# A change to a kernel

A Trainium2 kernel in raw Bass. Each change is traced through the code before it is run; then its result is given, and at the end why.

## The inputs

From the reference program:

~~~python
D_MODEL = 1024
BATCH = 1
SEQ = 512
DEPTH = 1
D_MIX = D_MODEL
D_REC = D_MIX // 2
D_ATT = D_MIX - D_REC
N_LRU_BLOCKS = 8
LRU_BLOCK = D_REC // N_LRU_BLOCKS
LRU_C = 8.0
CONV_WIDTH = 4
HEAD_DIM = 64
N_HEADS = D_ATT // HEAD_DIM
DILATED_PATTERNS = ((128, 1), (512, 4), (2048, 16))
ROPE_THETA = 10000.0
NORM_EPS = 1e-6
NEG_INF = -1e30
D_IN_PROJ = 2 * D_REC + 4 * D_ATT
SPLIT_IDX = (D_REC, 2 * D_REC, 2 * D_REC + D_ATT, 2 * D_REC + 2 * D_ATT, 2 * D_REC + 3 * D_ATT)
DEPTH_2 = 2
GRID_W = 64
CTX_LEN = 256
Q_BLOCK = 128
EPS = 1e-6
N_MOD = 6
A_HEADS = D_MODEL // 256
A_VDIM = 2 * HEAD_DIM
B_HEADS = D_MODEL // 128
B_KV_HEADS = B_HEADS // 4
B_GROUP = B_HEADS // B_KV_HEADS
A_Q = A_HEADS * 2 * HEAD_DIM
A_K = A_HEADS * 2 * HEAD_DIM
A_V = A_HEADS * A_VDIM
B_Q = B_HEADS * HEAD_DIM
B_K = B_KV_HEADS * HEAD_DIM
B_V = B_KV_HEADS * HEAD_DIM
EVEN_SPLITS = [A_Q, A_Q + A_K, A_Q + A_K + A_V, A_Q + A_K + A_V + B_Q, A_Q + A_K + A_V + B_Q + B_K]
MLA_NOPE = 64
def setup_inputs(seed=0):
    out = dict(first_inputs(seed))
    for name, value in second_inputs(seed + 1).items():
        if name != "x":
            out[name + "_2"] = value
    return out
def setup_inputs(seed=0):
    import zlib
    import numpy as np
    out = dict(_drawn_inputs(seed))
    spreads = {}
    factors = {'conv_b': 4.05,
     'b_rg_a': 8.0,
     'b_rg_x': 8.0,
     'b_ada_2': 4.578,
     'norm_mix_2': 3.808,
     'a_qk_norm_2': 6.244,
     'diff_lambda_2': 4.528,
     'a_subln_2': 2.972,
     'b_qk_norm_2': 8.0,
     'mla_q_norm_2': 8.0,
     'mla_kv_norm_2': 5.1,
     'mla_qk_norm_2': 8.0}
    for name, (base, spread) in spreads.items():
        noise = np.random.default_rng([zlib.crc32(name.encode()), seed]).standard_normal(out[name].shape)
        drawn = base * np.exp(spread * noise) if base else spread * noise
        out[name] = __import__('jax').numpy.asarray(drawn.astype(out[name].dtype))
    for name, factor in factors.items():
        out[name] = (out[name] * factor).astype(out[name].dtype)
    return out
~~~

## The kernel

This version passes the check below. Parts that the changes do not touch are left out, as marked.

~~~python
from contextlib import ExitStack
import numpy as np
import concourse.bass as bass
from concourse import mybir
ALU = mybir.AluOpType
ACT = mybir.ActivationFunctionType
F32 = mybir.dt.float32
FR = mybir.dt.float32r
I32 = mybir.dt.int32
U32 = mybir.dt.uint32
AX = mybir.AxisListType.X
D = 1024
# ... lines 13 to 33 left out
def perm(k):
    return slice(512 * (k // 4) + k % 4, 512 * (k // 4) + 512, 4)
def constants():
    ident = np.eye(128, dtype=np.float32)
# ... lines 38 to 57 left out
    return {"k_ident": ident, "k_mask": mask.astype(np.float32), "k_sel": sel.reshape(128, 384), "k_inv": inv,
# ... lines 59 to 63 left out
        self.sems, self.n, self.found, self.bank = {}, {}, {}, {}
# ... lines 65 to 68 left out
    def up(self, name, *key, by=1):
        n = self.n[name] = self.n.get(name, 0) + by
        self.found[(name, *key)] = n
        return self.sem(name), by
# ... lines 73 to 81 left out
    def up(self, name, *key, by=1):
        return self.c.up(name, *key, by=by)
    def read(self, *label):
        return self.c.sem(f"read{self.c.bank[label][0]}"), 1
    def bank_of(self, label):
        return self.c.bank[label][0]
    def wait_ge(self, name, *key):
        if name == "read":
            b, v = self.c.bank[key]
            name = f"read{b}"
        elif name == "full":
            name = f"full{self.c.bank[key][0]}"
            v = self.c.value(name, key)
        else:
            v = self.c.value(name, key)
        if self.seen.get(name, 0) < v:
            self.e.wait_ge(self.c.sem(name), v)
            self.seen[name] = v
# ... lines 100 to 102 left out
    def fill(self, b, *label):
        n = self.n.get(b, 0)
        if n and self.e.seen.get(f"read{b}", 0) < n:
            self.e.e.wait_ge(self.c.sem(f"read{b}"), n)
            self.e.seen[f"read{b}"] = n
        self.n[b] = n + 1
        self.c.bank[label] = (b, n + 1)
        return b
    def full(self, *label):
        return self.e.up(f"full{self.c.bank[label][0]}", *label)
def program(nc, T, out, known):
    ctx = ExitStack()
    with ctx:
        C = Counts(nc, ctx, known)
        v, s, g, pe, sp = nc.vector, nc.scalar, nc.gpsimd, nc.tensor, nc.sync
        V, S, G, P, Q = (Engine("V", v, C), Engine("S", s, C), Engine("G", g, C), Engine("P", pe, C),
                         Engine("Q", sp, C))
        K = Banks(P, C)
        arena = nc.sbuf_tensor("AR", [128, 207 * 256], F32)
        AR = arena.__enter__()
# ... lines 123 to 152 left out
        def bank(b):
            return PS[:, b, :]
# ... lines 155 to 168 left out
        M = Region(52, 11)
        XN0, H0, F0 = 63 * 256, 87 * 256, 111 * 256
# ... lines 171 to 174 left out
        XN6 = AR[:, XN0:XN0 + 24 * 256].rearrange("p (j d) -> p j d", j=6)
# ... lines 176 to 184 left out
        def st(n):
            a = stats[:, st_at[0]:st_at[0] + n]
            st_at[0] += n
            assert st_at[0] <= 480
            return a
        ident, sel, mask, inv = M.take(128), M.take(384), M.take(512), M.take(32)
        gq_at = M.at
# ... lines 192 to 203 left out
        cos_at = M.at
        cosb, sinb = M.take(128).rearrange("p (j f) -> p j f", j=4), M.take(128).rearrange("p (j f) -> p j f", j=4)
        lamc = M.take(8)
        tok = M.take(4)
        M.take(8)
        assert M.at == 4096 + 11184 and M.at + 512 + 336 == XN0
# ... lines 210 to 328 left out
        def rstd_mem(tag, n, tmp=None):
            tmp = st(3 * n) if tmp is None else tmp
# ... lines 331 to 363 left out
                e.wait_ge("full", "adab", l, j, ada_groups(l, j)[-1][0], 1)
# ... lines 365 to 368 left out
        def sp_bias(l, j):
# ... lines 370 to 376 left out
                Q.wait_ge("full", "adab", *BIAS_ROW[n - 1], ada_groups(*BIAS_ROW[n - 1])[-1][0], 1)
# ... lines 378 to 382 left out
            if Mm == 2:
                src = src.broadcast_to([2, 1024])
# ... lines 385 to 397 left out
        def pe_ada_end(l, j, b, b2=None):
# ... lines 399 to 407 left out
            else:
                for hf, b_ in enumerate((b, b2)):
                    K.fill(b_, "adat", l, j, hf)
                    for k in range(4 * hf, 4 * hf + 4):
                        m = pe.transpose(bank(b_)[:, 128 * (k % 4):128 * (k % 4) + 128],
                                         row_mem(l, j)[:, perm(k) if j > 2 else slice(128 * k, 128 * k + 128)], ident)
# ... lines 414 to 427 left out
        def dve_ada_end(l, j):
# ... lines 429 to 458 left out
            v.tensor_tensor(MC[j][:, :, 0:Mm], MC[j][:, :, 0:Mm], bcol_.unsqueeze(2).broadcast_to([128, 8, Mm]), ALU.add)\
# ... lines 460 to 491 left out
        NORM = {"n1": (X, XN6, 4, 0, -1, (0, 1)), "nc": (CX, XN6[:, 4:6, :], 2, 4, 0, (0, 1)),
                "ne": (X, XN6, 4, 0, 0, (0, 1)), "m0": (XALL, XN6, 6, 0, 0, (3, 4)),
                "m1": (XALL, XN6, 4, 0, 1, (3, 4))}
        HTP = {"n1": [(0, 4, 0)], "nc": [(4, 2, 1)], "ne": [(0, 4, 0)], "m0": [(0, 4, 0), (4, 2, 1)],
               "m1": [(0, 4, 0)]}
        def norm_mem(tag):
            SSQ[tag] = st(NORM[tag][2])
# ... lines 499 to 545 left out
        def pe_hT(tag, behind=None, chunks=(0, 8)):
            n = chunks[0] * len(HTP[tag])
            xn_wait(P, tag)
            for c in range(*chunks):
                for pi, (j0, nj, m_) in enumerate(HTP[tag]):
# ... lines 551 to 553 left out
                    for j in range(nj):
                        m = pe.transpose(bank(b)[:, 128 * j:128 * j + 128],
                                         XN6[:, j0 + j, perm(c) if tag in ("m0", "m1") else
                                             slice(128 * c, 128 * c + 128)], ident)
# ... lines 558 to 682 left out
        class Attn:
            def __init__(self, tag, units, Pb, Pt, masked=False, fill=(), fills=None, Rb=None):
                self.tag, self.units, self.Pb, self.Pt, self.masked = tag, units, Pb, Pt, masked
                self.Rb = Rb
                self.mx, self.den, self.rd = st(16), st(8), st(8)
# ... lines 688 to 740 left out
        def pe_turn_p(A, i, behind=None):
# ... lines 742 to 750 left out
            for k in range(A.units[i]["nk"] // 128):
                m = pe.transpose(psf[:, a + 128 * k:a + 128 * k + 128], pc[:, 128 * k:128 * k + 128], ident)
            if behind is not None:
                k = A.units[i]["nk"] // 128
                m = pe.transpose(psf[:, a + 128 * k:a + 128 * k + 128], behind, ident)
            m.then_inc(*K.full("tr", A.tag, i))
        def pe_attn(A, fill=None):
# ... lines 758 to 795 left out
        def act_attn(A, fill=None):
# ... lines 797 to 844 left out
        def dve_attn(A, fill=None):
# ... lines 846 to 887 left out
        def pool_pairs(A, fill=None):
            n = len(A.units)
            for step in range(n + 4):
# ... lines 891 to 904 left out
                if i % 2 and 0 <= i < n:
# ... lines 906 to 910 left out
                    g.tensor_copy(A.Rb[i // 2 % 2].rearrange("p (r f) -> p r f", r=2),
                                  A.rd[:, (i - 1) % 8:(i - 1) % 8 + 2].unsqueeze(2).broadcast_to([128, 2, 64]))\
# ... lines 913 to 917 left out
        def pe_pairs(A, fill=None):
# ... lines 919 to 949 left out
        def act_pairs(A, fill=None):
# ... lines 951 to 965 left out
        def dve_pairs(A, fill=None):
# ... lines 967 to 1010 left out
            V.wait_ge("read", "adab", 1, 2, ada_groups(1, 2)[0][0], 1)
# ... lines 1012 to 1039 left out
        def sp_loads_c():
            sp.dma_start(ident, T["k_ident"]).then_inc(*Q.up("dc", "x", by=16))
# ... lines 1042 to 1049 left out
        def sp_loads_late():
# ... lines 1051 to 1062 left out
            sp.dma_start(tok, T["k_tok"]).then_inc(*Q.up("d1", "x", by=16))
# ... lines 1064 to 1069 left out
        sa8, sa16, s16 = st(8), st(16), st(16)
# ... lines 1071 to 1080 left out
        def pe_colc():
            P.wait_ge("dc", "x")
            K.fill(7, "colc")
            pe.transpose(bank(7)[:, 0:24], rowsc, ident[0:24, 0:24]).then_inc(*K.full("colc"))
        def pe_cols():
            P.wait_ge("d0", "x")
            K.fill(7, "col")
            pe.transpose(bank(7)[:, 0:NROWS - 24], rows, ident[0:NROWS - 24, 0:NROWS - 24]).then_inc(*K.full("col"))
# ... lines 1089 to 1091 left out
        def pe_bcols():
            P.wait_ge("d2", "x")
            K.fill(5, "bcol")
            pe.transpose(bank(5)[:, 0:48], brows, ident[0:48, 0:48]).then_inc(*K.full("bcol"))
            K.fill(4, "pcol")
            for k in range(8):
                m = pe.transpose(bank(4)[:, 6 * k:6 * k + 6], prows[:, perm(k)], ident[0:6, 0:6])
# ... lines 1099 to 1130 left out
        stg = [AR[:, XN0 + 1024 * i:XN0 + 1024 * i + 1024] for i in range(2)]
        norm_mem("n1")
        pcol = st(4)
        ang, kk, rr_ = (AR[:, XN0 + 2048 + 128 * i:XN0 + 2176 + 128 * i].rearrange("p (j f) -> p j f", j=4)
                        for i in range(3))
        e4, d4, s2_, pl, nba, nbx, sp8, nsp8 = (st(4) for _ in range(8))
        A1, A2, A3, A4, A5 = (AR[:, XN0 + o:XN0 + o + 512] for o in (2560, 3072, 3584, 4096, 4608))
        YT = [A2, A3]
        def pe_pos():
            P.wait_ge("pos", 0)
            K.fill(6, "pos")
            pe.transpose(bank(6)[:, 0:4], pos_f, ident[0:4, 0:4]).then_inc(*K.full("pos"))
# ... lines 1143 to 1335 left out
        def dve_rope(n, j):
# ... lines 1337 to 1340 left out
            cb = cosb[:, j, :].unsqueeze(1).broadcast_to([128, 8, 32])
            sb = sinb[:, j, :].unsqueeze(1).broadcast_to([128, 8, 32])
# ... lines 1343 to 1355 left out
        def pe_qk_turn(n, j):
            b = K.fill(6 + j % 2, "qk", n, j)
            P.wait_ge("rope", n, j)
            for c in range(4):
                m = pe.transpose(bank(b)[:, 128 * c:128 * c + 128], stg[j % 2][:, 128 * c:128 * c + 128], ident)
# ... lines 1361 to 1438 left out
        def dve_s16():
            v.tensor_tensor(S16, ident[:, 0:16], ident[:, 32:48], ALU.add).then_inc(*V.up("s16"))
            for k in (64, 96):
                V.wait_ge("s16")
                v.tensor_tensor(S16, S16, ident[:, k:k + 16], ALU.add).then_inc(*V.up("s16", k))
# ... lines 1444 to 1486 left out
        ones, ssa, ssb, ssm, ssm2 = st(2), st(4), st(4), st(8), st(4)
# ... lines 1488 to 1567 left out
        def pe_ybT():
            P.wait_ge("yb", "n", 3)
            for c in range(4):
                b = K.fill(4 + c % 2, "ybT", c)
                for j in range(4):
                    m = pe.transpose(bank(b)[:, 128 * j:128 * j + 128], OO[:, j, 128 * c:128 * c + 128], ident)
# ... lines 1574 to 1654 left out
        TBL = AR[:, XN0 + 4096:XN0 + 6144].rearrange("p (s j c f) -> p s j c f", s=4, j=4, c=2)
        gq4 = gq.rearrange("p (s f) -> p s f", s=4)
        STG = []
        for i in range(2):
            o_ = XN0 + 2048 * i
# ... lines 1660 to 1664 left out
        def dve_tables():
# ... lines 1666 to 1671 left out
            for i in range(4):
                v.tensor_tensor(TBL[:, i, :, 0, :], gv[:, :, 0, :], gq4[:, i, :].unsqueeze(1).broadcast_to([128, 4, 64]),
                                ALU.mult).then_inc(*V.up("tbl", "c", i))
                gs = gq4[:, i, :].rearrange("p (r h f) -> p r h f", r=2, h=2)
                for r in range(2):
                    for hf in range(2):
                        o_ = 32 * r + 16 * hf
                        v.tensor_tensor(TBL[:, i, :, 1, o_:o_ + 16], gv[:, :, 1, o_:o_ + 16],
                                        gs[:, r, 1 - hf, :].unsqueeze(1).broadcast_to([128, 4, 16]), ALU.mult)\
                            .then_inc(*V.up("tbl", i))
        def dve_swap_mul(dst, src, tab, nh, q_, name, *key):
# ... lines 1683 to 1685 left out
            for r in range(2):
                for e_ in range(2):
                    t = v.tensor_tensor(dv[:, :, r, e_, :], sv[:, :, r, 1 - e_, :],
                                        tv_[:, r, e_, :].unsqueeze(1).broadcast_to([128, nh, q_]), ALU.mult)
# ... lines 1690 to 1788 left out
        def pe_even():
            for n, ev in enumerate(EVEN):
                pe_even_first() if ev == ("first",) else pe_even_mm(*ev)
                for kind, *ij in BEHIND.get(n, ()):
                    if kind == "ht":
# ... lines 1794 to 1797 left out
                        for c in range(4 if i < 4 else 2):
                            m = pe.transpose(bank(b)[:, 128 * c:128 * c + 128], UH[k % 3][:, 128 * c:128 * c + 128], ident)
# ... lines 1800 to 1861 left out
        def dve_head_b(i, j):
# ... lines 1863 to 1870 left out
            v.tensor_tensor(heads(A_), heads(src), r_.unsqueeze(2).broadcast_to([128, nh, 64]), ALU.mult)\
# ... lines 1872 to 1875 left out
            if j < 4:
                V.wait_ge("tbl", 3)
                v.tensor_tensor(heads(U_), heads(A_),
                                TBL[:, tset, j, 0, :].unsqueeze(1).broadcast_to([128, nh, 64]), ALU.mult)\
                    .then_inc(*V.up("hw"))
                dve_swap_mul(W_[:, 0:64 * nh], A_[:, 0:64 * nh], TBL[:, tset, j, 1, :], nh, 16, "hw")
                V.wait_ge("hw")
                t = v.tensor_tensor(U_[:, 0:64 * nh], U_[:, 0:64 * nh], W_[:, 0:64 * nh], ALU.add)
            else:
                t = v.tensor_tensor(heads(U_), heads(A_),
                                    gq4[:, tset, :].unsqueeze(1).broadcast_to([128, nh, 64]), ALU.mult)
            if nh == 2:
                t.then_inc(*V.up("hw"))
                V.wait_ge("hw")
# ... lines 1890 to 1898 left out
        O6 = XN6
# ... lines 1900 to 1946 left out
        ssA, gsc = st(24), st(1)
# ... lines 1948 to 1963 left out
        def dve_fillB(it):
# ... lines 1965 to 1975 left out
            if it[0] == "mul":
# ... lines 1977 to 1979 left out
                v.tensor_tensor(o3, o3, RS["sub"][1][:, 4 * j:4 * j + 4].unsqueeze(2).broadcast_to([128, 4, 128]),
# ... lines 1981 to 2023 left out
        def pe_oute_turn(j):
            b = K.fill(4 + j % 4, "ot", "oute", j)
            for c in range(4):
                m = pe.transpose(bank(b)[:, 128 * c:128 * c + 128], O6[:, j, 128 * c:128 * c + 128], ident)
# ... lines 2028 to 2075 left out
                        dve_oute_weights(q + 1)
        def pool_oute():
            for n in range(24):
                q, j = n // 6, n % 6
                dst = XALL[:, j, 256 * q:256 * q + 256]
                if q == 0:
                    G.wait_ge(f"dx{j}", 3) if j < 4 else G.wait_ge("d1", "c")
                G.wait_ge("read", "oute", q, j)
                g.tensor_tensor(dst, dst, tmps[n % 2][:, 0:256], ALU.add).then_inc(*G.up("res", "oute", n))
        norm_mem("m0")
        MLAST = {0: "oute", 1: "outo"}
        XDRAM = {0: T["x_rows"], 1: out.rearrange("a t d -> (a t) d")}
        lt, tk = AR[:, H0 + 768:H0 + 1536], AR[0:80, H0:H0 + 256]
        vals, idxu = AR[0:80, H0 + 512:H0 + 576], AR[0:80, H0 + 576:H0 + 640].bitcast(U32)
        idxf = AR[0:80, H0 + 640:H0 + 704]
        idxr, valr = (AR[0:80, H0 + 256 + 64 * i:H0 + 320 + 64 * i] for i in range(2))
        pick = [AR[0:64, H0 + 704 + 16 * i:H0 + 720 + 16 * i] for i in range(4)]
        def dims(l):
            return (6, 96, 96) if l == 0 else (4, 64, 128)
        def moe_mem(l):
# ... lines 2096 to 2102 stand in the diff
            parts = HTP[f"m{l}"]
            def route(half):
                P.wait_ge("wr", l)
                hT_wait(P, f"m{l}", 4 * half + 3)
                for pi, (n0, n1) in enumerate(((0, 512), (512, 768))[0:len(parts)]):
                    if half == 0:
                        K.fill(6 + pi, "route", l, pi)
                    for g_ in range(4):
                        m = pe.matmul(bank(6 + pi)[32 * g_:32 * g_ + 32, 0:n1 - n0], WR[:, 4 * half + g_, :],
                                      HT6[:, 4 * half + g_, n0:n1], start=(half == 0), stop=(half == 1),
                                      tile_position=(0, 32 * g_))
                    if half:
                        m.then_inc(*K.full("route", l, pi))
            pe_hT(f"m{l}", lambda c: route(0) if c == 4 else None)
            route(1)
        def pe_topk(l):
            nts = dims(l)[0]
            for pi in range(len(HTP[f"m{l}"])):
                P.wait_ge("read", "route", l, pi)
            P.wait_ge("s16", 96)
# ... lines 2123 to 2129 left out
            for j in range(4):
                m = pe.transpose(bank(7)[0:16, 128 * j:128 * j + 128], aff[:, j, :], ident)
            m.then_inc(*K.full("tk", l, 0))
            if nts == 6:
                K.fill(6, "tk", l, 1)
                for j in range(2):
                    m = pe.transpose(bank(6)[0:16, 128 * j:128 * j + 128], aff[:, 4 + j, :], ident)
                m.then_inc(*K.full("tk", l, 1))
        def pe_idx(l):
# ... lines 2139 to 2141 left out
            pe.transpose(bank(7)[0:64, 0:16], idxf[0:16, :], ident[0:16, 0:16])
            pe.transpose(bank(7)[0:64, 16:32], vals[0:16, :], ident[0:16, 0:16]).then_inc(*K.full("ix", l, 7))
            pe.transpose(bank(6)[0:64, 0:16], idxr[32:48, :], ident[32:48, 32:48])
            pe.transpose(bank(6)[0:64, 16:32], valr[32:48, :], ident[32:48, 32:48]).then_inc(*K.full("ix", l, 6))
            if l == 0:
                pe.transpose(bank(3)[0:32, 32:48], idxf[64:80, 0:32], ident[64:80, 64:80])
                pe.transpose(bank(3)[0:32, 48:64], vals[64:80, 0:32], ident[64:80, 64:80])                    .then_inc(*K.full("ix", l, 3))
        def dve_topk(l):
# ... lines 2150 to 2162 left out
            v.tensor_tensor(aff, b3, mm_.unsqueeze(2).broadcast_to([128, nts, 16]), ALU.subtract)\
# ... lines 2164 to 2169 left out
            v.tensor_tensor(aff, aff, mm_.unsqueeze(2).broadcast_to([128, nts, 16]), ALU.mult).then_inc(*V.up("aff", l))
# ... lines 2171 to 2194 left out
        def act_aff(l):
            nts = dims(l)[0]
            S.wait_ge("read", "lg", l)
            s.activation(MSC[:, 0:16 * nts], MSC[:, 0:16 * nts], ACT.Exp).then_inc(*S.up("aff_e", l))
        def dve_idx(l):
            if l:
                V.wait_ge("scat", 0, 15)
            V.wait_ge("full", "ix", l, 6)
            v.tensor_copy(AR[0:64, H0 + 736:H0 + 768], bank(6)[0:64, 0:32]).then_inc(*V.read("ix", l, 6))
            V.wait_ge("full", "ix", l, 7)
            ia, va, ib, vb = bank(7)[0:64, 0:16], bank(7)[0:64, 16:32], pick[2], pick[3]
            V.wait_ge("read", "ix", l, 6)
            v.tensor_tensor(pick[0], va, vb, ALU.is_ge).then_inc(*V.up("pick", l, 0))
            v.tensor_tensor(pick[1], ia, ib, ALU.subtract).then_inc(*V.up("pick", l, 1))
            V.wait_ge("pick", l, 1)
            v.tensor_tensor(pick[1], pick[1], pick[0], ALU.mult).then_inc(*V.up("pick", l, 2))
            V.wait_ge("pick", l, 2)
            v.tensor_tensor(IDX[0:64, :], pick[1], ib, ALU.add).then_inc(*V.up("idx", l, 0))
            if l:
                v.tensor_tensor(GTC[0:64, :], pick[1], ib, ALU.add).then_inc(*V.up("idx", l, 1))
# ... lines 2215 to 2220 stand in the diff
                    t = v.tensor_copy(GTC[32 * q_:32 * q_ + 32, :], bank(3)[0:32, 48:64])
# ... lines 2222 to 2227 stand in the diff
            o = [("ib", 0, 0), ("ib", 1, 0), ("gx", 0, 0), ("turn_x", 0, 0), ("gate", 0, 0), ("gate", 0, 1), ("ib", 2, 0),
                 ("gx", 1, 0), ("turn_x", 1, 0)]
            for e in range(16):
                o += [("up", e, 0), ("up", e, 1)]
                if e < 15:
                    o += [("gate", e + 1, 0), ("turn_a", e, 0), ("gate", e + 1, 1)]
                else:
                    o += [("turn_a", e, 0)]
                if e + 2 < 16:
                    o += [("gx", e + 2, 0)]
                o += [("down", e, 0)]
                if e + 2 < 16:
                    o += [("turn_x", e + 2, 0)]
                if e + 3 < 16:
                    o += [("ib", e + 3, 0)]
                o += [("down", e, 1)]
            return o
        def moe_order():
            o = [("turn_x", 0, 0), ("gate", 0, 0), ("gate", 0, 1), ("turn_x", 1, 0)]
            for e in range(16):
                o += [("up", e, 0), ("up", e, 1)]
                if e < 15:
                    o += [("gate", e + 1, 0), ("turn_a", e, 0), ("gate", e + 1, 1)]
                else:
                    o += [("turn_a", e, 0)]
                o += [("down", e, 0)]
                if e + 2 < 16:
                    o += [("turn_x", e + 2, 0)]
                o += [("down", e, 1)]
            return o
        xF0 = [AR[:, H0 + 768 * i:H0 + 768 * i + 768].rearrange("p (k c) -> p k c", c=96) for i in range(2)]
        aL0 = [AR[:, H0 + 1536 + 512 * i:H0 + 2048 + 512 * i].rearrange("p (k c) -> p k c", c=128) for i in range(2)]
        aC0 = [AR[:, H0 + 2560 + 256 * i:H0 + 2816 + 256 * i].rearrange("p (k c) -> p k c", c=128) for i in range(2)]
        acL = [AR[:, XN0 + 4096 + 512 * i:XN0 + 4608 + 512 * i] for i in range(2)]
        acC = [AR[:, XN0 + 5120 + 256 * i:XN0 + 5376 + 256 * i] for i in range(2)]
# ... lines 2263 to 2268 stand in the diff
                    turns[0] += 1
                    b = K.fill(6 + turns[0] % 2, "tx", 0, e, hf)
                    for k in range(4):
                        m = pe.transpose(bank(b)[:, 96 * k:96 * k + 96], xs[e % 3][:, perm(4 * hf + k)],
                                         ident[0:96, 0:96])
                    m.then_inc(*K.full("tx", 0, e, hf))
            def turn_a(e):
                turns[0] += 1
                b = K.fill(6 + turns[0] % 2, "ta", 0, e)
                P.wait_ge("read", "up0", e)
                for c in range(4):
                    o_ = 256 * (c // 2) + c % 2
                    m = pe.transpose(bank(b)[:, 128 * c:128 * c + 128], acL[e % 2][:, o_:o_ + 255:2], ident)
                m.then_inc(*K.full("ta", 0, e))
                turns[0] += 1
                b = K.fill(6 + turns[0] % 2, "tc", 0, e)
                P.wait_ge("read", "upc", e)
                for c in range(2):
                    m = pe.transpose(bank(b)[:, 128 * c:128 * c + 128], acC[e % 2][:, c::2], ident)
# ... lines 2288 to 2294 stand in the diff
                        turn_a(e)
                else:
                    b = {"gate": 0, "up": 2, "down": 4}[kind]
                    if h == 0:
                        K.fill(b, kind + "0", e)
                        K.fill(b + 1, kind + "c", e)
                    if kind == "down":
                        P.wait_ge("read", "ta", 0, e)
                        P.wait_ge("read", "tc", 0, e)
                    else:
                        P.wait_ge("x0T", e)
                    weight_wait(P, (kind, 0, e, h))
                    w = weight((kind, 0, e, h))
                    def latents():
                        for c in range(4):
                            op = aL0[e % 2][:, c, 64 * h:64 * h + 64] if kind == "down" else xF0[e % 2][:, 4 * h + c, 0:64]
                            for q_ in range(2):
                                t = pe.matmul(bank(b)[64 * q_:64 * q_ + 64, :], op, w[:, c, 512 * q_:512 * q_ + 512],
                                              start=(h == 0 and c == 0), stop=(h == 1 and c == 3),
                                              tile_position=(0, 64 * q_))
                        return t
                    def context():
                        for c in range(4):
                            if kind == "down":
                                o_ = 32 * (2 * h + c // 2)
                                op = aC0[e % 2][:, c % 2, o_:o_ + 32]
                            else:
                                op = xF0[e % 2][:, 4 * h + c, 64:96]
                            for q_ in range(4):
                                t = pe.matmul(bank(b + 1)[32 * q_:32 * q_ + 32, 0:256], op,
                                              w[:, c, 256 * q_:256 * q_ + 256], start=(h == 0 and c == 0),
                                              stop=(h == 1 and c == 3), tile_position=(0, 32 * q_))
                        return t
                    if h == 0:
                        latents()
                        if kind == "gate" and e:
                            turn_a(e - 1)
                        if kind == "down" and e + 2 < 16:
                            turn_x(e + 2)
                        m = context()
                    else:
                        context()
# ... lines 2337 to 2342 stand in the diff
                    if e >= 2:
                        S.wait_ge("full", "ta", 0, e - 2)
                        S.wait_ge("full", "tc", 0, e - 2)
                    s.activation(acL[e % 2], bank(0), ACT.Tanh, scale=0.5).then_inc(*S.up("th", 0, e, 0))
                    s.activation(acC[e % 2], bank(1)[:, 0:256], ACT.Tanh, scale=0.5).then_inc(*S.up("th", 0, e, 1))
                if kind == "turn_a":
                    if e >= 2:
                        S.wait_ge("used", ("down", 0, e - 2, 1))
                    S.wait_ge("full", "ta", 0, e)
                    s.copy(aL0[e % 2], bank(S.bank_of(("ta", 0, e))).rearrange("p (k c) -> p k c", c=128))\
                        .then_inc(*S.read("ta", 0, e))
                    S.wait_ge("full", "tc", 0, e)
                    s.copy(aC0[e % 2], bank(S.bank_of(("tc", 0, e)))[:, 0:256].rearrange("p (k c) -> p k c", c=128))\
                        .then_inc(*S.read("tc", 0, e))
        def dve_experts0():
            yo = moe_mem(0)[1]
            mod_wait(V, "m0")
            V.wait_ge("gt2", 0)
            for gi in (3, 4):
                V.wait_ge("read", "adab", 0, 5, gi, 1)
            toks = ((0, 0, 64), (1, 64, 96))
            for kind, e, h in moe_order():
                if kind == "turn_x":
# ... lines 2366 to 2368 left out
                    for hf in range(2):
                        V.wait_ge("full", "tx", 0, e, hf)
                        b3 = bank(V.bank_of(("tx", 0, e, hf)))[:, 0:384].rearrange("p (k c) -> p k c", c=96)
                        for m_, c0, c1 in toks:
                            t = v.tensor_tensor(x_[:, 4 * hf:4 * hf + 4, c0:c1], b3[:, :, c0:c1],
                                                MG[4][:, 4 * hf:4 * hf + 4, m_:m_ + 1].broadcast_to([128, 4, c1 - c0]),
                                                ALU.mult)
                        t.then_inc(*V.read("tx", 0, e, hf))
                    V.wait_ge("read", "tx", 0, e, 0)
                    V.wait_ge("read", "tx", 0, e, 1)
                    for m_, c0, c1 in toks:
                        t = v.tensor_tensor(x_[:, :, c0:c1], x_[:, :, c0:c1],
                                            MC[3][:, :, m_:m_ + 1].broadcast_to([128, 8, c1 - c0]), ALU.add)
# ... lines 2382 to 2414 left out
        XS1 = AR[:, gq_at:gq_at + 512]
        ST1 = [a_.rearrange("p (j c) -> p j c", j=4) for a_ in (AR[:, cos_at:cos_at + 256], sel[:, 0:256])]
        def pe_experts1():
            nb_ = 0
            for kind, e, h in moe1_order():
                if kind == "ib":
                    nb_ += 1
                    b = K.fill(6 + nb_ % 2, "ib", 1, e)
                    P.wait_ge("idx", 1, 1)
                    pe.matmul(bank(b)[:, 0:64], GTC[0:64, e:e + 1].broadcast_to([64, 128]), ident[0:64, 0:64], start=True,
                              stop=True).then_inc(*K.full("ib", 1, e))
                elif kind == "gx":
                    nb_ += 1
                    b = K.fill(6 + nb_ % 2, "gx", 1, e)
                    P.wait_ge("read", "ib", 1, e)
                    for j in range(4):
                        for q_ in range(2):
                            m = pe.matmul(bank(b)[64 * q_:64 * q_ + 64, :], ST1[e % 2][:, j, :],
                                          XN6[:, j, 512 * q_:512 * q_ + 512], start=(j == 0), stop=(j == 3),
                                          tile_position=(0, 64 * q_))
                    m.then_inc(*K.full("gx", 1, e))
                elif kind == "turn_x":
                    nb_ += 1
                    b = K.fill(6 + nb_ % 2, "tx", 1, e)
                    P.wait_ge("read", "gx", 1, e)
                    for c in range(4):
                        m = pe.transpose(bank(b)[:, 128 * c:128 * c + 128], XS1[:, c::4], ident)
                    m.then_inc(*K.full("tx", 1, e))
                elif kind == "turn_a":
# ... lines 2444 to 2446 left out
                    for c in range(4):
                        m = pe.transpose(bank(b)[:, 128 * c:128 * c + 128], ac1[e % 2][:, c::4], ident)
# ... lines 2449 to 2472 left out
        def act_experts1():
            for kind, e, h in moe1_order():
                if kind == "gx":
                    if e:
                        S.wait_ge("full", "tx", 1, e - 1)
# ... lines 2478 to 2491 left out
        def dve_experts1():
# ... lines 2493 to 2496 left out
            for kind, e, h in moe1_order():
                if kind == "ib":
                    if e >= 2:
                        V.wait_ge("full", "gx", 1, e - 2)
                    V.wait_ge("full", "ib", 1, e)
                    v.tensor_tensor(ST1[e % 2], bank(V.bank_of(("ib", 1, e)))[:, 0:64].unsqueeze(1).broadcast_to([128, 4, 64]),
                                    tok.unsqueeze(2).broadcast_to([128, 4, 64]), ALU.is_equal).then_inc(*V.read("ib", 1, e))
                if kind == "turn_x":
                    if e >= 2:
                        V.wait_ge("used", ("up", 1, e - 2, 1))
                    V.wait_ge("full", "tx", 1, e)
                    v.tensor_tensor(xF1[e % 2].rearrange("p (h k) c -> p h k c", h=2),
                                    bank(V.bank_of(("tx", 1, e))).rearrange("p (k h c) -> p h k c", k=4, h=2),
                                    MG[4][:, :, 0:1].rearrange("p (h k) m -> p h k m", h=2).broadcast_to([128, 2, 4, 64]),
                                    ALU.mult).then_inc(*V.read("tx", 1, e))
                    V.wait_ge("read", "tx", 1, e)
                    v.tensor_tensor(xF1[e % 2], xF1[e % 2], MC[3][:, :, 0:1].broadcast_to([128, 8, 64]), ALU.add)\
# ... lines 2514 to 2516 left out
                    v.scalar_tensor_tensor(ac1[e % 2], ac1[e % 2], 1.0, bank(V.bank_of(("gate1", e))), ALU.add,
                                           ALU.mult).then_inc(*V.read("gate1", e))
                if kind == "up" and h == 1:
                    V.wait_ge("used", (kind, 1, e, 1))
                    V.wait_ge("read", "gate1", e)
                    v.scalar_tensor_tensor(ac1[e % 2], ac1[e % 2], 0.5, bank(V.bank_of(("up1", e))), ALU.mult,
                                           ALU.mult).then_inc(*V.read("up1", e))
                if kind == "down" and h == 1:
                    V.wait_ge("used", (kind, 1, e, 1))
                    if e >= 2:
                        V.wait_ge("scat", 1, e - 2)
                    b = V.bank_of(("down1", e))
                    for q_ in range(2):
                        p_ = slice(64 * q_, 64 * q_ + 64)
                        t = v.scalar_tensor_tensor(yo[e % 2][:, 512 * q_:512 * q_ + 512], bank(b)[p_, :], GT[p_, e:e + 1],
                                                   GB[3][p_, 512 * q_:512 * q_ + 512], ALU.mult, ALU.mult)
                    t.then_inc(*V.read("down1", e))
        def pool_experts(l):
            nts, R, Mc = dims(l)
            xs, yo = moe_mem(l)
# ... lines 2537 to 2544 stand in the diff
            def scatter(e):
                if l == 0:
                    G.wait_ge("read", "down0", e)
                    G.wait_ge("read", "downc", e)
                else:
                    G.wait_ge("read", "down1", e)
                G.wait_ge("xw", l)
                if e:
                    G.wait_ge("scat", l, e - 1)
                g.indirect_dma_start(XDRAM[l], bass.IndirectOffsetOnAxis(ap=IDX[0:R, e:e + 1], axis=0), yo[e % 2], None,
                                     compute_op=ALU.add).then_inc(*G.up("scat", l, e, by=16))
            G.wait_ge("read", MLAST[l], *((1, 3) if l else (3, 5)))
# ... lines 2557 to 2563 stand in the diff
                    gather(e + 3)
                scatter(e)
        def act_moe(l):
            tag = f"m{l}"
            if l:
                S.wait_ge("wr", 0)
            s.dma_start(wrt.rearrange("p (h c) e -> p h (c e)", h=2), T["w_router_2"][l].rearrange("(h p c) e -> p h (c e)", h=2, c=4)).then_inc(*S.up("rt", l, by=16))
            act_norm(tag)
            act_hT(tag)
            act_aff(l)
            s.preload_act_table_set("exp_and_others")
            act_gate(l)
            act_experts1() if l else act_experts0()
        def dve_moe(l):
            tag = f"m{l}"
            for h in range(2):
                dve_ada_row(l, 3, h)
            def fourth():
                for h in range(2):
                    dve_ada_row(l, 4, h)
            dve_norm(tag, fourth)
            dve_ada_end(l, 3)
            dve_ada_end(l, 4)
# ... lines 2587 to 2592 stand in the diff
                for h in range(2):
                    pe_ada_mm(l, j, h, b0 + h)
            pe_ada_end(l, 3, 6, 7)
            pe_ada_end(l, 4, 0, 1)
            pe_route(l)
            pe_topk(l)
            for h in range(2):
# ... lines 2600 to 2605 stand in the diff
            xn_wait(Q, f"m{l}")
            if l == 0:
                sp.dma_start(T["h_rows"][0:128 * nts, :].rearrange("(j p) d -> p j d", p=128), XN6[:, 0:nts, :])\
                    .then_inc(*Q.up("hw", l, by=16))
            res_wait(Q, MLAST[l])
            sp.dma_start(XDRAM[l].rearrange("(j p) d -> p j d", p=128), XALL[:, 0:nts, :])\
                .then_inc(*Q.up("xw", l, by=16))
        st_at[0] = 0
        ssx = st(6)
        rstd_mem("x0", 3)
        rstd_mem("x1", 3)
        cqT = AR[:, F0:F0 + 1024].rearrange("p (c t) -> p c t", c=2)
        ckT = AR[:, F0 + 1024:F0 + 1792]
        krn = AR[:, F0 + 1792:F0 + 1984].rearrange("p (j f) -> p j f", j=6)
        TM = AR[:, F0 + 1984:F0 + 2496].rearrange("p (s j c f) -> p s j c f", s=2, j=4, c=2)
        GRP = []
        for i in range(2):
            o_ = F0 + 9152 - 6656 * i
            GRP.append((AR[0:96, o_:o_ + 2048].rearrange("p (h t) -> p h t", h=4),
                        AR[0:96, o_ + 2048:o_ + 5120].rearrange("p (h t) -> p h t", h=4),
                        AR[:, o_ + 5120:o_ + 6656].rearrange("p (j n) -> p j n", j=6)))
        gmt = AR[:, XN0 + 5760:XN0 + 6016]
        raw = AR[:, XN0:XN0 + 2496].rearrange("p (j n) -> p j n", j=6)
        junk = AR[:, XN0 + 2496:XN0 + 2752]
        ss = st(18)
# ... lines 2631 to 2633 left out
        sq_q, sq_k, sq_r = (AR[:, XN0 + o:XN0 + o + n] for o, n in ((2752, 256), (3008, 128), (3136, 32)))
        sh_row, sq_x = AR[:, XN0 + 4096:XN0 + 4512], AR[:, XN0 + 2752:XN0 + 3776]
        sh_pad = AR[:, XN0 + 4512:XN0 + 4768].rearrange("p (k m) -> p k m", m=32)
# ... lines 2637 to 2675 left out
        def pe_xT(j):
            P.wait_ge(f"xr{j}", 0)
            for hf in range(2):
                b = K.fill(4 + hf, "xT", j, hf)
                for k in range(4):
                    m = pe.transpose(bank(b)[:, 128 * k:128 * k + 128],
                                     XALL[:, j, 512 * hf + 128 * k:512 * hf + 128 * k + 128], ident)
                m.then_inc(*K.full("xT", j, hf))
        def dve_xT(j):
            m_ = 0 if j < 4 else 1
            V.wait_ge("mod", 1, 1, m_)
            for hf in range(2):
                V.wait_ge("full", "xT", j, hf)
                v.tensor_tensor(HTB[j % 3][:, 4 * hf:4 * hf + 4, :],
                                bank(4 + hf).rearrange("p (k t) -> p k t", k=4),
                                MG[1][:, 4 * hf:4 * hf + 4, m_:m_ + 1].broadcast_to([128, 4, 128]), ALU.mult)\
                    .then_inc(*V.read("xT", j, hf))
        def dve_tables_odd():
# ... lines 2694 to 2698 left out
            for i in range(2):
                gr_ = gm[:, 96 * i + 64:96 * i + 96]
                v.tensor_tensor(TM[:, i, :, 0, :], gv[:, :, 0, :], gr_.unsqueeze(1).broadcast_to([128, 4, 32]), ALU.mult)
                for q_ in range(4):
                    o_, p_ = 8 * q_, 8 * (q_ ^ 1)
                    v.tensor_tensor(TM[:, i, :, 1, o_:o_ + 8], gv[:, :, 1, o_:o_ + 8],
                                    gr_[:, p_:p_ + 8].unsqueeze(1).broadcast_to([128, 4, 8]), ALU.mult)\
# ... lines 2706 to 2712 left out
        def pe_odd():
# ... lines 2714 to 2726 left out
            for kind, *a in ODD:
# ... lines 2728 to 2739 left out
                elif kind == "C":
# ... lines 2741 to 2743 left out
                    for c in range(0 if j < 4 else 2, 3):
                        m = pe.transpose(bank(b)[:, 128 * c:128 * c + 128], raw[:, j, 128 * c:128 * c + 128], ident)
# ... lines 2746 to 2768 left out
        def dve_odd():
            dve_ada(1, 0)
            V.wait_ge("mcol", 1, 0)
            v.tensor_copy(sh_pad.rearrange("p k (a m) -> p k a m", m=2), MC[0].unsqueeze(2).broadcast_to([128, 8, 16, 2]))\
# ... lines 2773 to 2788 left out
            for kind, *a in ODD:
# ... lines 2790 to 2812 left out
                elif kind == "C":
                    j = a[0]
                    V.wait_ge("full", "cT", j)
                    if j < 4:
                        v.tensor_tensor(AR[:, F0:F0 + 1536].rearrange("p (c t) -> p c t", c=3)[:, :, 128 * j:128 * j + 128],
                                        bank(2)[:, 0:384].rearrange("p (c t) -> p c t", c=3),
                                        nq.unsqueeze(2).broadcast_to([128, 3, 128]), ALU.mult).then_inc(*V.read("cT", j))
# ... lines 2820 to 2827 left out
        def pool_kr(j):
            kr_ = raw[:, j, 384:416]
            G.wait_ge("rs", ("od", j))
            g.tensor_tensor(kr_, kr_, RS[("od", j)][1][:, 2:3].broadcast_to([128, 32]), ALU.mult).then_inc(*G.up("krl", j))
# ... lines 2832 to 2851 left out
        STM = [(AR[:, o_:o_ + 512], AR[:, p_:p_ + 384], AR[:, p_ + 384:p_ + 512], AR[:, p_ + 512:p_ + 544])
               for o_, p_ in ((XN0 + 4096, XN0 + 4608), (H0 + 4608, H0 + 5120))]
        STM.append((mask, AR[:, XN0 + 5152:XN0 + 5536], AR[:, XN0 + 5536:XN0 + 5664], AR[:, XN0 + 5664:XN0 + 5696]))
# ... lines 2855 to 2876 left out
        def pe_up(gi, i):
            if 0 <= i - LAG[gi] < 10:
# ... lines 2879 to 2884 left out
                for h in range(4):
                    m = pe.transpose(bank(b)[0:96, 128 * h:128 * h + 128], U_[:, 96 * h:96 * h + 96], ident)
# ... lines 2887 to 2935 left out
        def dve_up(gi, i):
# ... lines 2937 to 2952 left out
            if 0 <= i - 2 < 10:
# ... lines 2954 to 2970 left out
                v.tensor_tensor(Av[:, :, 0:64], Av[:, :, 0:64], y_[:, 0:4].unsqueeze(2).broadcast_to([128, 4, 64]),
                                ALU.mult).then_inc(*V.up("upn", gi, k))
                if isq:
                    v.tensor_tensor(Av[:, :, 64:96], Av[:, :, 64:96],
                                    y_[:, 4:8].unsqueeze(2).broadcast_to([128, 4, 32]), ALU.mult)\
                        .then_inc(*V.up("upw", gi, k))
        def pool_up(gi, i):
            k = i - 1
            if 0 <= k < 10 and not UP[gi][k][1]:
# ... lines 2980 to 2987 left out
                g.tensor_copy(U_.rearrange("p (h f) -> p h f", h=4)[:, :, 64:96],
                              krn[:, j, :].unsqueeze(1).broadcast_to([128, 4, 32])).then_inc(*G.up("upk", gi, k))
            k = i - 2
            if 0 <= k < 10:
# ... lines 2992 to 2998 left out
                t = g.tensor_tensor(Uv[:, :, 0:64], Av[:, :, 0:64], gg.unsqueeze(1).broadcast_to([128, 4, 64]), ALU.mult)
                if isq:
                    G.wait_ge("upw", gi, k)
                    g.tensor_tensor(Uv[:, :, 64:96], Av[:, :, 64:96],
                                    TM[:, 0, j, 0, :].unsqueeze(1).broadcast_to([128, 4, 32]), ALU.mult)
                    for q4 in range(4):
                        p4 = q4 ^ 1
                        t = g.tensor_tensor(Wv[:, :, 8 * q4:8 * q4 + 8], Av[:, :, 64 + 8 * p4:72 + 8 * p4],
                                            TM[:, 0, j, 1, 8 * q4:8 * q4 + 8].unsqueeze(1).broadcast_to([128, 4, 8]),
# ... lines 3008 to 3012 left out
        OT4 = AR[:, XN0:XN0 + 4096].rearrange("p (c t) -> p c t", c=8)
# ... lines 3014 to 3158 left out
            pool_odd()
            pool_pairs(ATO, lambda it: pool_up(it[1], it[2]))
            G.wait_ge("read", "pv", "o", 63)
            g.memset(RB0, 0.0).then_inc(*G.up("rb0", 1))
            pool_outo(tmps)
            pool_wr(1)
            pool_experts(1)
        def sync():
            for i, (key, src) in enumerate(LOADS):
                slot, no, (k, n) = LOAD_AT[key]
                if i == 0:
                    sp_loads_c()
                if i == 1:
                    sp_loads()
                if i == 3:
                    sp_loads_rows()
                if i == 6:
                    sp_loads_late()
                if key == ("kvup",):
                    Q.wait_ge("xr5", 0)
# ... lines 3179 to 3185 stand in the diff
                    sp_moe(1)
                if key == ("ada", 0, 4, 1):
                    Q.wait_ge("full", "oute", 1, 5)
                if key[0:3] in (("ada", 0, 3), ("ada", 0, 4)):
                    Q.wait_ge("full", "pv", "eb", 47)
                if key[0:2] == ("wout", 1):
                    Q.wait_ge("sgb", 3)
                    Q.wait_ge("full", "qk", 3, 3)
                if key[0] == "even" and no == 0:
                    for gi in range(2):
                        Q.wait_ge("full", "adab", 0, 2, ada_groups(0, 2)[gi][0], 1)
                    Q.wait_ge("read", "ada", 0, 2, 1)
                elif key[0] == "even" and PASS.index(key[1:]) < 2:
                    Q.wait_ge("full", "ada", 0, 2, PASS.index(key[1:]))
                if key[0] == "even" and PASS.index(key[1:]) == 3:
                    for j in range(4):
                        Q.wait_ge("x1", j)
                        sp.dma_start(T["x_rows"][128 * j:128 * j + 128, :], X[:, j, :]).then_inc(*Q.up(f"dx{j}", 2, by=16))
                if key == ("oute", 0):
                    even_done(Q, 8)
# ... lines 3206 to 3286 left out
~~~

## The check

Each version is built for the chip and then run in the instruction-level simulator with its race detector on. The run must end, and the outputs must be finite and agree with the reference within bounds. A version can fail by a data race, a semaphore race, a deadlock, NaN or inf, wrong values, a read of memory that it has not written, or a refusal by the build. The simulator fills memory that was never written with NaN and refuses most reads of bytes that still belong to an earlier tile.

## Change 1, to the kernel above

~~~diff
--- before.py
+++ after.py
@@ -2096,7 +2096,7 @@
             R = dims(l)[1]
             if l:
                 return None, [AR[0:R, o:o + 1024] for o in (32 * 256, 40 * 256)]
-            xs = [AR[0:R, o:o + 1024] for o in (XN0, XN0 + 1024, 32 * 256)]
+            xs = [AR[0:R, o:o + 1024] for o in (XN0 + 1024, 32 * 256, XN0)]
             yo = [AR[0:R, XN0 + 2048 + 1024 * i:XN0 + 3072 + 1024 * i] for i in range(2)]
             return xs, yo
         def pe_route(l):
@@ -2215,6 +2215,8 @@
             if l == 0:
                 V.wait_ge("full", "ix", l, 3)
                 v.tensor_copy(IDX[64:96, :], bank(3)[0:32, 32:48]).then_inc(*V.up("idx", l, 1))
+                v.tensor_tensor(F0C[0:64, :], pick[1][:, 0:1], ib[:, 0:1], ALU.add).then_inc(*V.up("idx", l, 2))
+                v.tensor_copy(F0C[64:96, :], bank(3)[0:32, 32:33]).then_inc(*V.up("idx", l, 3))
             v.tensor_tensor(GT[0:64, :], va, vb, ALU.max).then_inc(*V.read("ix", l, 7))
             if l == 0:
                 for q_ in range(4):
@@ -2222,6 +2224,22 @@
                 t.then_inc(*V.read("ix", l, 3))
             V.wait_ge("read", "ix", l, 7)
             v.tensor_copy(GT[64:128, :], GT[0:64, :]).then_inc(*V.up("gt2", l))
+        F0C = st(1)[0:96, :]
+        STL = AR[:, cos_at:cos_at + 256].rearrange("p (j c) -> p j c", j=4)
+        STC = AR[:, gq_at:gq_at + 64].rearrange("p (j c) -> p j c", j=2)
+        def pe_pick0():
+            b = K.fill(5, "ib", 0, 0)
+            P.wait_ge("idx", 0, 3)
+            pe.matmul(bank(b)[:, 0:96], F0C.broadcast_to([96, 128]), ident[0:96, 0:96], start=True, stop=True)\
+                .then_inc(*K.full("ib", 0, 0))
+        def dve_pick0():
+            V.wait_ge("full", "ib", 0, 0)
+            b5 = bank(5)
+            v.tensor_tensor(STL, b5[:, 0:64].unsqueeze(1).broadcast_to([128, 4, 64]),
+                            tok.unsqueeze(2).broadcast_to([128, 4, 64]), ALU.is_equal).then_inc(*V.up("pick", 0, 3))
+            v.scalar_tensor_tensor(STC, b5[:, 64:96].unsqueeze(1).broadcast_to([128, 2, 32]), -512.0,
+                                   tok[:, 0:2].unsqueeze(2).broadcast_to([128, 2, 32]), ALU.add, ALU.is_equal)\
+                .then_inc(*V.read("ib", 0, 0))
         def idx_wait(e, l):
             e.wait_ge("idx", l, 1 - l)
         def moe1_order():
@@ -2263,6 +2281,21 @@
         def pe_experts0():
             xs, _ = moe_mem(0)
             turns = [0]
+            def pick_x():
+                P.wait_ge("read", "ib", 0, 0)
+                P.wait_ge("pick", 0, 3)
+                for hf in range(2):
+                    turns[0] += 1
+                    b = K.fill(6 + turns[0] % 2, "tx", 0, 0, hf)
+                    for k in range(4):
+                        f_ = perm(4 * hf + k)
+                        for j in range(4):
+                            m = pe.matmul(bank(b)[:, 96 * k:96 * k + 64], XN6[:, j, f_], STL[:, j, :], start=(j == 0),
+                                          stop=(j == 3))
+                        for j in range(2):
+                            m = pe.matmul(bank(b)[:, 96 * k + 64:96 * k + 96], XN6[:, 4 + j, f_], STC[:, j, :],
+                                          start=(j == 0), stop=(j == 1))
+                    m.then_inc(*K.full("tx", 0, 0, hf))
             def turn_x(e):
                 P.wait_ge(f"gath{e % 3}", 0, e)
                 for hf in range(2):
@@ -2288,7 +2321,9 @@
                 m.then_inc(*K.full("tc", 0, e))
             for kind, e, h in moe_order():
                 if kind == "turn_x":
-                    if e < 2:
+                    if e == 0:
+                        pick_x()
+                    if e == 1:
                         turn_x(e)
                 elif kind == "turn_a":
                     if e == 15:
@@ -2337,6 +2372,7 @@
                         m = latents()
                     m.then_inc(*P.up("used", (kind, 0, e, h)))
         def act_experts0():
+            S.wait_ge("hw", 0)
             for kind, e, h in moe_order():
                 if kind == "gate" and h == 1:
                     S.wait_ge("used", (kind, 0, e, 1))
@@ -2537,8 +2573,8 @@
             def gather(e):
                 idx_wait(G, l)
                 G.wait_ge("hw", l)
-                if e >= 3:
-                    G.wait_ge("full", "tx", l, e - 3, *([1] if l == 0 else []))
+                if e >= 2:
+                    G.wait_ge("full", "tx", 0, max(0, e - 3), 1)
                 g.indirect_dma_start(xs[e % 3], None, T["h_rows"],
                                      bass.IndirectOffsetOnAxis(ap=IDX[0:R, e:e + 1], axis=0))\
                     .then_inc(*G.up(f"gath{e % 3}", l, e, by=16))
@@ -2557,7 +2593,7 @@
             if l:
                 idx_wait(G, l)
             else:
-                for e in range(3):
+                for e in (1, 2):
                     gather(e)
             for e in range(16):
                 if l == 0 and e < 13:
@@ -2587,6 +2623,8 @@
             dve_hT(tag)
             dve_topk(l)
             dve_idx(l)
+            if l == 0:
+                dve_pick0()
             dve_experts1() if l else dve_experts0()
         def pe_moe(l):
             for j, b0 in ((3, 6), (4, 4)):
@@ -2600,6 +2638,8 @@
                 pe_ada_mm(l, 5, h, 4 + h)
             pe_gate(l)
             pe_idx(l)
+            if l == 0:
+                pe_pick0()
             pe_experts1() if l else pe_experts0()
         def sp_moe(l):
             nts = dims(l)[0]
@@ -3179,7 +3219,7 @@
                 if key[0] == "ada" and key[3] == 1 and key[2] in (2, 5):
                     sp_bias(key[1], key[2])
                 if key == ("gate", 0, 1, 0):
-                    Q.wait_ge("gath0", 0, 0)
+                    Q.wait_ge("gath1", 0, 1)
                 if key == ("up", 0, 0, 1):
                     sp_moe(0)
                 if key == ("gate", 1, 1, 1):
~~~

### Trace

**Step 1. The diff, hunk by hunk.**
- `moe_mem`: the layer 0 `xs` slots rotate to XN0+1024, 32*256, XN0.
- `dve_idx`: two new writes to `F0C` (96 rows, one column), keys `("idx",0,2)` and `("idx",0,3)`.
- New `F0C`, `STL` (256 columns at `cos_at`), `STC` (64 columns at `gq_at`), `pe_pick0` (bank 5, label `ib 0 0`) and `dve_pick0` (key `("pick",0,3)`, `read5`).
- `pick_x`: one-hot matmuls from `XN6` into banks 7 and 6, labels `tx 0 0 hf`.
- PE order: e == 0 uses `pick_x`; e == 1 keeps `turn_x`.
- `act_experts0`: wait on `hw 0`.
- `gather`: waits from e >= 2 on `full tx 0 max(0,e-3) 1`; the first gathers are 1 and 2.
- Calls of the new functions; Q waits `gath1 0 1` in place of `gath0 0 0`.

**Step 2. Slots and gathers.** XN6 is 6144 columns from XN0, tile j at XN0+1024j. Gather 1 goes to xs[1] = 32*256, outside XN6. Gather 2 goes to xs[2] = XN0, which is tile 0 and a source of `pick_x`. Does it land under the matmuls? It first waits `full tx 0 max(0,-1)=0, 1`, which the last matmul of `pick_x` increments. TensorE matmuls complete in program order, so all forty-eight are done. At loop trip e=0, gather 3 writes XN0+1024 behind the same label. Gather 4 waits tx 0 1 1, after `turn_x(1)` read xs[1]. Gather 15 waits tx 0 12 1, the last reader of xs[0]. Each slot is closed by its wait.

The 32*256 region receives its first gather earlier in Pool's order than before, but behind the same `idx`, `hw` and `MLAST` waits.

**Step 3. Gather semaphores.** gath0 now starts with e=3, at value 16; gath1 with e=1, gath2 with e=2. `turn_x(3)` waits `gath0 0 3`. Q waits `gath1 0 1` = 16. Can gather 4 help meet that? Gather 4 is behind tx 0 1, and PE produced that only after its own wait for all 16 of gather 1. No mixing. No printed line still names `gath0 0 0`.

**Step 4. F0C.** `pick[1][:,0:1] + ib[:,0:1]` follows `V.wait_ge("pick", l, 2)`, and `ib` is pick[2], covered by `read ix 6`. Rows 64 to 95 copy `bank(3)[0:32, 32:33]`, expert 0's column, after `full ix 3` and before the read increment of that bank. All 96 rows are written before `("idx",0,3)`, for which PE waits. Layer 0's `idx_wait` still names key 1. `st(1)` adds one column; the sum against 480 cannot be formed from the printed lines.

**Step 5. pe_pick0.** The stationary is F0C broadcast to [96,128], the moving operand is ident[0:96,0:96], so out[m,n] = F0C[n] in 96 columns of one bank. Values reach 767, exact in fp32. `K.fill(5, ...)` waits for earlier readers of bank 5. The j=5 ada matmul uses 4+h, so bank 5 is recent; could its reader stand behind `dve_pick0`? Its release lines are left out. `dve_experts0` itself waits for `read adab 0 5` after `dve_pick0`; on printed lines V there waits for another engine's read. `act_gate` precedes `act_experts0`, so the new S wait cannot hold it. No cycle is shown.

**Step 6. dve_pick0.** STL[p,j,c] compares index c with tok[p,j], as layer 1's ST1 does. STC computes (index - 512) == tok[:,0:2]. Are context indices offset by 512? IDX[64:96] is a plain copy of the same bank 3 values and addresses `h_rows`, whose context rows are tiles 4 and 5, so yes. Each instruction has one PSUM tensor and one SBUF tensor, which the Trainium skill's PSUM page allows. Shapes [128,4,64] and [128,2,32] match the slices of 256 and 64 columns. The tok load is `d1`; V's own wait for it is left out, though Pool's `d1` wait precedes the residuals that the norm consumes.

STL overwrites cosb and sinb, STC the first part of the gq area. Printed uses are `dve_rope`, `dve_tables` and `dve_head_b`, all earlier. The odd tables' source lines are left out, but `gmt` has exactly 4·2·32 = 256 columns, a separate table for them.

**Step 7. pick_x arithmetic.** lhsT is XN6[:, j, f_], 128 tokens by 128 stride-4 features; rhs is 64 columns. out is features by tokens, the layout of the replaced transpose. k=3, hf=1: perm(7) = 515..1023 step 4, columns 288 to 384. Do the repeated `start` flags damage sums? `start` clears bits over the bank, not data, as the Trainium skill's PSUM page states, and each group ends before the next opens. PE waits both `read ib` and `pick 3`, so both tables are ready. turns = 1, 2 gives banks 7 and 6, whose ix reads `fill` waits for.

**Step 8. The lost ordering by gather 0.** Gate 0 no longer depends on `hw`, yet acL and acC start at XN0+4096, tiles still read by the h_rows DMA. `S.wait_ge("hw", 0)` precedes the first Tanh. The yo writes at XN0+2048 follow `used down 0 0 1`, behind S's ta copy, so they inherit it. PE's reads of XN6 precede them through `x0T`. xF0[0] covers the pick scratch at H0+704..768, read only earlier by V itself; IDX is not there.

Is the `hw` count sound, since V also increments that name? Pool's wait uses the same total, and the h_rows DMA adds the last 16 of it; the V increments belong to the even phase, long done.

**Step 9. Deadlock.** Pool: gather 1 needs idx and hw; gather 2 needs `pick_x`, which needs only V and bank reads. Q issues h_rows at ("up",0,0,1), and its wait at ("gate",0,1,0) needs that DMA as the old one did. S waits for hw only after `act_gate`. Later bank 5 fill `downc 0` needs read5, given by STC. Nothing closes a loop.

**Step 10. Weighing.** No fault is found. The riskiest new access is gather 2 onto XN0 while one-hot matmuls read XN6, closed by `G.wait_ge("full", "tx", 0, max(0, e - 3), 1)`; next is Tanh over the DMA's source, closed by the hw wait. Left-out lines (stats budget, later users of the table areas) keep some doubt. The forecast is a pass.

Verdict before the run: it passes the check (chance of passing: 80 in 100).

### Result

The version passed the check.

## Why change 1 passed

A near version failed with a data race:

~~~text
RaceCondition: Single-core race (core 0)
WRITE(AR) without proper synchronization with prior op READ(AR) that updates s_hw to 54, but this WRITE only waited on s_hw >= 38. The prior op is SDMA packets on HWDGE queue of SP (qSPDynamicHW) engines 0,1,2,3,4,5,6,7,8,9,10,11,12,13,14,15 (#105 on engine 0).
Prior Instruction I-20135 :  SP DMACopy wait:S[s_xn_a]>=8 out=[dt.float32@h_rows_set:[[1024, 128], [131072, 6], [1, 1024]]] in=[dt.float32@AR_set+16128:[[52992, 128], [1024, 6], [1, 1024]]] queue=qSPDynamicHW mode=Copy oob_is_err=True cce_op=AluOpType.bypass single_packet=False ant_dge_precooked=True  update:S[s_hw]+=16
[cut]
~~~

From that version to this one:

~~~diff
--- before.py
+++ after.py
@@ -2373,4 +2373,5 @@
                     m.then_inc(*P.up("used", (kind, 0, e, h)))
         def act_experts0():
+            S.wait_ge("hw", 0)
             for kind, e, h in moe_order():
                 if kind == "gate" and h == 1:
~~~

The weakest place is the first Tanh of layer 0's experts. It writes `acL[0]` at XN0+4096 and `acC[0]` at XN0+5120, inside tiles 4 and 5 of XN6. The h_rows DMA, issued from SP, reads all six tiles.

Before this change the order came indirectly. `gather(0)` waited for `hw`, `turn_x(0)` waited for that gather, and the gate matmuls and Tanh followed. Now `pick_x` builds expert 0's rows straight from XN6, and no link of that path waits for the DMA. `S.wait_ge("hw", 0)` puts the order back on the writing engine.

The near version differs by that one line. Its message names the DMA reading from AR+16128 (63·256 = XN0) and an AR write that waited only for s_hw >= 38, where 54 was due: one DMA of 16 short. The writer is not named; the Tanh is likely, since the added line guards it directly. The rule, from the message, is that an engine's write over a DMA's source must be ordered behind that DMA's read, here by its full increment.

Gather 2 lands on tile 0. It is held by the new wait on `tx 0 0 1` and by `G.wait_ge("hw", l)`. The later yo writes inherit the order through `read ta`, `used down` and V.

On a chip. No chip run of this version is shown, and a pass in the simulator leaves that open.

The trace in hindsight. Step 8 decided it: it saw that gate 0 "no longer depends on `hw`", found the Tanh targets in tiles the DMA still reads, and closed the risk with the added wait. The near run confirms that account, and 38 + 16 = 54 agrees with its claim that the DMA adds the last 16. Step 5 rested on left-out lines for bank 5's earlier reader. Step 6 did so for V's wait on `tok` and for later users of the table areas, with `gmt` as "a separate table" inferred from its size. Step 4 left the 480 budget open. In the simulator the pass settles these doubts.

To carry over. When a computed operand replaces a gathered one, list what the gather's waits also ordered, such as later writes over the source of a DMA still in flight, and check that each such writer has its own wait or inherits one.
